# A change to a kernel

A Trainium2 kernel in raw Bass. Each change is traced through the code before it is run; then its result is given, and at the end why.

## The inputs

From the reference program:

~~~python
D_MODEL = 1024
BATCH = 1
SEQ = 1024
DEPTH = 1
GRID_W = 64
CTX_LEN = 256
HY_WIDTH = D_MODEL // 4
NA_HEAD_DIM = 64
NA_WIDTH = D_MODEL // 2
NA_HEADS = NA_WIDTH // NA_HEAD_DIM
LRU_WIDTH = D_MODEL // 4
LRU_BLOCKS = 4
MIX_WIDTH = HY_WIDTH + NA_WIDTH + LRU_WIDTH
IN_WIDTH = 3 * HY_WIDTH + 3 * NA_WIDTH + 2 * LRU_WIDTH
HY_ORDER = 2
HY_SHORT_CONV = 3
HY_BANDS = 16
HY_EMB = 2 * HY_BANDS + 1
HY_FILTER_HIDDEN = 64
HY_FAST_DECAY = 0.3
HY_SLOW_DECAY = 1.5
HY_DECAY_TARGET = 1e-2
NA_WIN_ROWS = 8
NA_WIN_COLS = 16
NA_COL_BLOCK = 16
NA_KEY_COLS = 32
LRU_CONV = 4
LRU_C = 8.0
D_FF = -(-8 * D_MODEL // (3 * 256)) * 256
RMS_EPS = 1e-6
NEG_INF = -1e30
kernel_name = 'hybrid_hyena_natten_rglru_diffusion_block'
~~~

The reference program's inputs, by name, type and shape:

~~~text
x: float32 [1, 1024, 1024]
c: float32 [1, 1024]
ctx: float32 [1, 256, 1024]
c_ctx: float32 [1024]
ada_w: float32 [1, 1024, 6144]
ada_b: float32 [1, 6144]
g_mix_pre: float32 [1, 1024]
g_mix_post: float32 [1, 1024]
g_ffn_pre: float32 [1, 1024]
g_ffn_post: float32 [1, 1024]
w_in: float32 [1, 1024, 2816]
w_out: float32 [1, 1024, 1024]
hy_conv_w: float32 [1, 3, 768]
hy_conv_b: float32 [1, 768]
hy_f_w1: float32 [1, 33, 64]
hy_f_b1: float32 [1, 64]
hy_f_w2: float32 [1, 64, 64]
hy_f_b2: float32 [1, 64]
hy_f_w3: float32 [1, 64, 1024]
hy_f_freq: float32 [1, 2, 64]
hy_bias: float32 [1, 2, 256]
na_rpb: float32 [1, 8, 15, 31]
lru_conv_w: float32 [1, 4, 256]
lru_conv_b: float32 [1, 256]
lru_wa: float32 [1, 2, 4, 64, 64]
lru_ba: float32 [1, 2, 256]
lru_wi: float32 [1, 2, 4, 64, 64]
lru_bi: float32 [1, 2, 256]
lru_lam: float32 [1, 2, 256]
ffn_w_gu: float32 [1, 1024, 5632]
ffn_w_down: float32 [1, 2816, 1024]
~~~

## The kernel

This version passes the check below. Parts that the changes do not touch are left out, as marked.

~~~python
import math
from contextlib import ExitStack
import numpy as np
import concourse.bass as bass
from concourse import mybir
F32 = mybir.dt.float32
F32R = mybir.dt.float32r
ALU = mybir.AluOpType
ACT = mybir.ActivationFunctionType
AX = mybir.AxisListType.X
ds = bass.ds
P = 128
D = 1024
SEQ = 1024
CTX = 256
KT = D // P
HALF = 512
GRID_W = 64
ROWS = SEQ // GRID_W
HY = D // 4
HEADS = 8
DH = 64
WIN_R, WIN_C = 8, 16
FF = 2816
FT = FF // P
ALL = CTX + SEQ
# ... lines 27 to 29 left out
TWO_PI_HEAD = 6.28125
TWO_PI_REST = 2.0 * math.pi - TWO_PI_HEAD
# ... lines 32 to 44 stand in the diff
M_LAST = (2, 3, 0, 1, 4, 5, 6, 7)
FEATS = (18, 19, 20, 21) + tuple(range(6)) + tuple(range(10, 18)) + tuple(range(6, 10))
# ... lines 47 to 50 left out
    for fi in range(2, len(FEATS)):
# ... lines 52 to 54 left out
FIRST = [min(j for j, job in enumerate(JOBS) if job[0] == fi) for fi in range(len(FEATS))]
LAST = [max(j for j, job in enumerate(JOBS) if job[0] == fi) for fi in range(len(FEATS))]
# ... lines 57 to 61 left out
ACT_ONLY = 20
RSQ2 = math.sqrt(0.5)
# ... lines 64 to 76 stand in the diff
    a = np.arange(P)
    th = np.stack([np.pi * (((8 * a[:, None] + b) * (2 * a[None, :] + 1)) % 4096) / 2048 for b in range(RAD)])
    ftab = np.stack([np.cos(th), -np.sin(th)], 2)
# ... lines 80 to 82 left out
    tt = t.astype(np.float32) / np.float32(SEQ)
    bands = np.arange(1, 17, dtype=np.float32)
    ang = np.float32(2 * math.pi) * tt[:, None] * bands[None, :]
    z = np.concatenate([tt[:, None], np.cos(ang), np.sin(ang)], 1).astype(np.float32).T
    deltas = np.abs(np.linspace(math.log(1e-2) / 0.3, math.log(1e-2) / 1.5, HY, dtype=np.float32))
    decay = np.exp(-tt[:, None] * deltas[None, :]).astype(np.float32)
    mask = []
    for rb, kind, _ in TABLES:
        kc0, w = KIND_COLS[kind]
        cb = (0, 1, 3)[kind]
        r, c = np.divmod(np.arange(P), 16)
        r, c = rb * 8 + r, cb * 16 + c
        r0, c0 = np.clip(r - WIN_R // 2, 0, ROWS - WIN_R), np.clip(c - WIN_C // 2, 0, GRID_W - WIN_C)
        kr, kc = 4 * rb + np.arange(KROWS), kc0 + np.arange(w)
        ok_r = (kr[None] >= r0[:, None]) & (kr[None] < r0[:, None] + WIN_R)
        ok_c = (kc[None] >= c0[:, None]) & (kc[None] < c0[:, None] + WIN_C)
        ok = (ok_r[:, :, None] & ok_c[:, None, :]).reshape(P, 3, 4, w).transpose(0, 1, 3, 2)
# ... lines 100 to 110 stand in the diff
KROWS = 12
KIND_COLS = ((0, 24), (8, 32), (40, 24))
# ... lines 113 to 130 left out
def program(nc, A, out):
    ctx = ExitStack()
    with ctx:
# ... lines 134 to 138 left out
        P_HY, P_Q, P_KV, P_XG, H_, S_, SM = 24576, 49152, 65536, 116736, 124928, 157696, 206848
        arena = nc.alloc_sbuf_tensor("arena", [P, 212832 // 4], F32)
        raw = at("raw", 0, [2, D])
        w_hi = at("w_hi", 8192, [2, D], F32R)
        w_lo = at("w_lo", 16384, [2, D], F32R)
# ... lines 144 to 149 left out
        ha_hi = at("ha_hi", H_, [KT, ALL], F32R)
        ha_lo = at("ha_lo", H_ + 40960, [KT, ALL], F32R)
        xm = at("xm", H_ + 40960, [KT, ALL])
        eo = at("eo", P_HY, [RAD, 2, 2 * HY])
        eo_lo = at("eo_lo", P_HY, [RAD, 2, 2 * HY], F32R)
        eo_hi = at("eo_hi", 57344, [RAD, 2, 2 * HY], F32R)
        kev = at("kev", 106496, [2, 2, 2 * HY])
        ktmp = at("ktmp", 122880, [2 * HY])
# ... lines 158 to 162 left out
        hb_row = [at("hb_row0", H_ + 8192, [2 * HY], F32R), at("hb_row1", H_ + 3072, [2 * HY], F32R)]
        one_row = at("one_row", H_ + 18432, [P], F32R)
# ... lines 165 to 170 left out
        h2f = at("h2f", H_ + 10240, [HALF])
        w3s = at("w3s", H_ + 12288, [2, 2, HY])
        w3eo = at("w3eo", H_ + 16384, [2, 2, HY])
# ... lines 174 to 298 left out
        ps = ctx.enter_context(nc.psum_tensor("ps", [P, 8, 512], F32))
# ... lines 300 to 306 left out
        ks_out = [sem(f"ks_out{r}") for r in range(2)]
        spec = nc.dram_tensor("spec", (2, RAD, P, 2, HY), F32, kind="Internal").ap()
        lraw_ld = [sem("lraw_ld0"), sem("lraw_ld1")]
        lfree = [sem("lfree0"), sem("lfree1")]
        lhi, llo, ljob, x_r, k_bias, e_lod, v_ed = [sem(n) for n in ("lhi", "llo", "ljob", "x_r", "k_bias", "e_lod", "v_ed")]
        kraw_ld = [sem("kraw_ld0"), sem("kraw_ld1")]
        khi, klo, kjob, kv_rd, kv_ok, k_acc, e_hi, e_lo, x_lod = [
            sem(n) for n in ("khi", "klo", "kjob", "kv_rd", "kv_ok", "k_acc", "e_hi", "e_lo", "x_lod")]
# ... lines 315 to 324 left out
        k_ps, k_abs, k_eo, k_fix, kc_ok = [sem(n) for n in ("k_ps", "k_abs", "k_eo", "k_fix", "kc_ok")]
        amix_ok = sem("amix_ok")
        x_sq, x_rs, x_sqrt, x_n, x_tp, x_mod, x_hi, x_lo = [sem("x_" + n) for n in ("sq", "rs", "sqrt", "n", "tp", "mod", "hi", "lo")]
# ... lines 328 to 341 left out
        n_rc, N_RC0 = f1_ps, 8
        n_rb, N_RB0 = f1_cp, 8
# ... lines 344 to 356 stand in the diff
        tl_ok, TL_OK0 = x_mod, 24
# ... lines 358 to 373 stand in the diff
        p1_d = nc.dram_tensor("p1_d", (FT, P, HALF), F32, kind="Internal").ap()
        cg_d = nc.dram_tensor("cg_d", (FT, P, HALF), F32, kind="Internal").ap()
# ... lines 376 to 380 left out
        w_in = A["w_in"][0].rearrange("(k p) n -> p k n", p=P)
        w_out = A["w_out"][0].rearrange("(k p) n -> p k n", p=P)
        w_gu = A["ffn_w_gu"][0].rearrange("(k p) n -> p k n", p=P)
# ... lines 384 to 392 left out
        def first_rows(o):
            first, second = (0, 8) if o else (24, 32)
# ... lines 395 to 404 left out
        def lat_pieces(j):
# ... lines 406 to 419 left out
            row, end = max(a - CTX, 0) // GRID_W, (z - CTX) // GRID_W
# ... lines 421 to 430 left out
        def value_tiles(g):
            bank = ps[:, 4 + g % 4, :]
# ... lines 433 to 449 left out
        def _(sp):
            sp.dma_start(rowsC[0:1, :].rearrange("p (a n) -> p a n", a=2), A["hy_f_b1"].unsqueeze(1).broadcast_to([1, 2, 64])).then_inc(id_ld, 16)
            sp.dma_start(rowsC[1:2, :].rearrange("p (a n) -> p a n", a=2), A["hy_f_b2"].unsqueeze(1).broadcast_to([1, 2, 64])).then_inc(id_ld, 16)
            sp.dma_start(rowsC[2:4, :].rearrange("p (a n) -> p a n", a=2), A["hy_f_freq"][0].unsqueeze(1).broadcast_to([2, 2, 64])).then_inc(id_ld, 16)
            sp.dma_start(ident[:], A["ident"]).then_inc(id_ld, 16)
# ... lines 455 to 466 left out
            sp.dma_start(selc[:], A["selc"]).then_inc(par_ld, 16)
            sp.dma_start(ones[:], A["ones"]).then_inc(par_ld, 16)
            def raw_dma(b, J, src, nk=KT, first=False):
                if not first:
                    sp.wait_ge(lo_done, J - 1)
                sp.dma_start(raw[:, b, 0:nk * P].rearrange("p (k n) -> p k n", n=P), src).then_inc(raw_ld[b], 16)
# ... lines 473 to 485 left out
            def lat_raw(fi):
                if fi >= 2:
                    sp.wait_ge(llo, fi - 1)
                f = FEATS[fi]
                sp.dma_start(raw[:, fi % 2, :].rearrange("p (k n) -> p k n", n=P), w_in[:, :, f * P:(f + 1) * P]).then_inc(lraw_ld[fi % 2], 16)
            sp.dma_start(hrow[0:1, :], A["hy_bias"].rearrange("a o c -> a (o c)")).then_inc(par_ld, 16)
# ... lines 492 to 498 stand in the diff
            k_raw(1)
            for q in range(4):
                sp.dma_start(ada0[q][:], ada[:, :, q * HALF:(q + 1) * HALF]).then_inc(mix_ld[q], 16)
            def x_dma(n):
# ... lines 503 to 514 stand in the diff
                x_dma(n)
            sp.wait_ge(k_eo, 2 * RAD)
            x_dma(9)
            sp.wait_ge(ada_mm, 2)
# ... lines 519 to 545 stand in the diff
                for d in range(2):
                    for c in range(2):
                        for e in range(2):
                            sp.dma_start(l_w[64 * e:64 * e + 64, g * 4 + d * 2 + c, :], A[name][0, d, 2 * c + e]).then_inc(lw_ld, 16)
            for fi in range(2, 4):
                lat_raw(fi)
            sp.wait_ge(rz_ld, 16)
            sp.dma_start(rpad[:, 4:19, 8:39], A["na_rpb"][0]).then_inc(rp_ld, 16)
# ... lines 554 to 563 left out
            def fft_filter(o):
                for j in range(RAD):
                    dst = kf1[:, j] if o else kf0[0][:, j] if j < 6 else kf0[1][:, j - 6]
                    sp.dma_start(dst, spec[o, j]).then_inc(kspec_ld[o], 16)
# ... lines 568 to 594 left out
            sp.dma_start(mask[:], A["mask"]).then_inc(mask_ld, 16)
# ... lines 596 to 725 left out
        def _(act):
            def split(J, half, b):
                act.wait_ge(raw_ld[b], half * 16 + 16)
                if not isinstance(J, int) or J >= 2:
                    act.wait_ge(job_done, J - 1)
                act.activation(w_hi[:, b, :], raw[:, b, :], ACT.Copy).then_inc(hi_done, 1)
# ... lines 732 to 744 left out
            act.dma_start(zf[0:33, :], A["zfeat"]).then_inc(flt_ld, 16)
            act.dma_start(w12[0:33, 0, :], A["hy_f_w1"][0]).then_inc(flt_ld, 16)
            for j in range(2):
                act.dma_start(w12[64 * j:64 * j + 64, 1, :], A["hy_f_w2"][0]).then_inc(id_ld, 16)
            for j in range(2):
                act.dma_start(w3s[64 * j:64 * j + 64].rearrange("p o x c -> p (o x c)"), A["hy_f_w3"][0]).then_inc(dec_ld, 16)
            act.dma_start(dec[:], A["decay"]).then_inc(dec_ld, 16)
            stats_dma(6)
            stats_dma(7)
            for layer, dst in ((0, h1), (1, h2f)):
# ... lines 755 to 762 left out
            act.activation(lam[:, 1, :], lam[:, 0, :], ACT.Exp, scale=-1.0).then_inc(lam_a, 1)
# ... lines 764 to 770 stand in the diff
            mean_square(7)
            def filter_head(k):
                act.activation(eo_hi[:, k].rearrange("p x c -> p (x c)"), eo[:, k].rearrange("p x c -> p (x c)"), ACT.Copy).then_inc(e_hi, 1)
            def magnitudes(t):
# ... lines 775 to 780 left out
                act.activation(kabs[t % 2][:], eo[:, TILE[t]], ACT.Abs).then_inc(k_abs, 1)
# ... lines 782 to 790 left out
            def mod_rows(ch):
# ... lines 792 to 796 left out
                act.activation(arow[:, ch % 2, :], ps[:, 6 - 2 * (ch % 2), :], ACT.Copy).then_inc(arow_ok, 1)
            def head_of(J):
                split(J, J // 2, J % 2)
            def normalise(n):
                if n >= 8:
                    act.wait_ge(late_ld[n - 8], 16)
                else:
                    act.wait_ge(x_ld[n % 6], 16 * (n // 6 + 1))
                act.activation(xin_all(n), xin_all(n), ACT.Copy, scale=rx[:, n:n + 1]).then_inc(x_n, 1)
            def input_heads(G, half):
                a, z = TURNS[G]
                for k in range(4 * half, 4 * half + 4):
# ... lines 809 to 818 stand in the diff
            mean_square(8)
            for n in range(4):
                mean_square(n)
            act.wait_ge(k_bias, 1)
            spectrum_copy(0)
            k_head(2)
# ... lines 825 to 830 left out
            act.activation(rx[:], rx[:], ACT.Sqrt).then_inc(x_sqrt, 1)
# ... lines 832 to 864 stand in the diff
                pieces = lat_pieces(j)
                for i, (dst, src, scale) in enumerate(pieces):
                    ins = act.activation(dst, src, ACT.Copy, scale=scale)
# ... lines 868 to 892 left out
            def channels_in(c):
                act.wait_ge(c_tp, c + 1)
                act.activation(p_hy[:, c, :], ps[:, 4 + 2 * (c % 2):6 + 2 * (c % 2), :].rearrange("p a n -> p (a n)"),
                               ACT.Copy).then_inc(c_ev, 1)
            def second_in(o, i):
# ... lines 898 to 907 stand in the diff
                act.wait_ge(ks_out[r], 256)
            def by_block(ap, rb):
                return ap[:, rb * HALF:(rb + 1) * HALF].rearrange("p (r b c) -> p b r c", b=4, c=16)
            def key_heads(hp):
# ... lines 912 to 914 left out
                act.activation(kh[b][:], p_kv[:, hp, :], ACT.Copy).then_inc(kh_ok, 1)
                for rb in range(2):
                    ins = act.activation(qh[b][:, 4 * rb:4 * rb + 4].rearrange("p b (r c) -> p b r c", c=16), by_block(p_q[:, hp, :], rb), ACT.Copy)
# ... lines 918 to 963 left out
            def mix_head(k):
                if 2 <= k < 6:
                    act.wait_ge(ot_free, 8 * (k - 1))
                act.activation(hm_hi[k][:], mix_src(k, 0), ACT.Copy).then_inc(m_hi, 1)
            for g in VALUES_ACT:
                act.wait_ge(v_tp, g + 1)
                dst, src = value_tiles(g)
                act.activation(dst, src, ACT.Copy).then_inc(v_ev, 1)
# ... lines 972 to 1118 left out
            for n, m in enumerate(M_LAST[1::2]):
# ... lines 1120 to 1123 left out
                act.activation(yd[:, m, :], ps[:, m, :], ACT.Copy).then_inc(y0_a, 1)
            def x1_columns(q):
                act.wait_ge(t_tp, q + 1)
                act.activation(x1t[:, q, :], ps[:, 4 + 2 * (q % 2):6 + 2 * (q % 2), :].rearrange("p a b -> p (a b)"), ACT.Copy).then_inc(t_ev, 1)
            def down_out(k):
# ... lines 1129 to 1134 left out
                act.activation(ydg[:, k % 2, :], ps[:, 2 + k % 2, :], ACT.Copy, scale=gffn[:, k:k + 1]).then_inc(dn_free, 1)
            act.activation(arec[:, 0, :], ones[:, 0:2], ACT.Sqrt)
            act.wait_ge(a1_lo, A1_LO0 + FT)
# ... lines 1138 to 1153 left out
        def _(pool):
            def rest(i, J0, b):
                pool.wait_ge(hi_done, i * 2 + (J0 + b + 1))
                pool.tensor_tensor(w_lo[:, b, :], raw[:, b, :], w_hi[:, b, :].bitcast(F32), ALU.subtract).then_inc(lo_done, 1)
# ... lines 1158 to 1161 left out
            def lat_rest(fi):
# ... lines 1163 to 1166 left out
                    pool.wait_ge(llo, fi)
                pool.wait_ge(lhi, fi + 1)
# ... lines 1169 to 1184 stand in the diff
            k_rest(0)
            for n, k in enumerate(TILE):
                if n not in DVE_SPLIT:
                    pool.wait_ge(k_abs, n + 1)
                    pool.wait_ge(e_hi, n + 1)
                    pool.tensor_tensor(eo_lo[:, k].rearrange("p x c -> p (x c)"), eo[:, k].rearrange("p x c -> p (x c)"),
                                       eo_hi[:, k].bitcast(F32).rearrange("p x c -> p (x c)"), ALU.subtract).then_inc(e_lo, 1)
            k_rest(1)
# ... lines 1193 to 1201 stand in the diff
            lat_rest(1)
            input_rests(2, 1)
            for fi in range(2, len(FEATS)):
                lat_rest(fi)
            def key_rests(hp):
                b = hp % 2
                pool.wait_ge(kh_ok, 2 * hp + 1)
                for a in range(0, ALL, ALL // 4):
                    part = slice(a, a + ALL // 4)
# ... lines 1211 to 1254 left out
            def pair_rest(u, r):
                src = raw2[:, u % 2, 1, HALF:D] if r == 3 else (s3, s2, s1, None, s4)[r][:]
                pool.wait_ge(wh_ok, WH_OK0 + NP * u + r + 1)
                pool.tensor_tensor(wlo[r][:], src, whi[r][:].bitcast(F32), ALU.subtract).then_inc(wl_ok, 1)
# ... lines 1259 to 1272 left out
        def _(dve):
# ... lines 1274 to 1328 left out
            def window_taps(p, x):
                dve.wait_ge(k_ps, 2 * p + x + 1)
                for e in range(2):
                    k = TILE[2 * p + e]
                    dve.tensor_tensor(eo[:, k, x].rearrange("p (o c) -> p o c", o=2),
                                      ps[:, 2 * e + x, :].rearrange("p (o c) -> p o c", o=2),
                                      dec[:, k:k + 1, :].broadcast_to([P, 2, HY]), ALU.mult).then_inc(k_eo, 1)
# ... lines 1336 to 1339 left out
            dve.nop().then_inc(lam_d, 1)
# ... lines 1341 to 1345 left out
            dve.nop().then_inc(k_fix, 1)
# ... lines 1347 to 1365 left out
            dve.wait_ge(k_eo, 4 * RAD // 2)
            link(dve.tensor_copy(one_row[0:1, :], ones[0:1, :]))
            dve.wait_ge(k_acc, RAD)
# ... lines 1369 to 1371 left out
            dve.tensor_tensor(hb_row[1][0:1, :], hrow[0:1, :], hb_row[0][0:1, :].bitcast(F32), ALU.subtract).then_inc(k_bias, 1)
            dve.tensor_scalar(nrow[0:1, :], ps[0:1, 5, :], float(SEQ), None, ALU.mult).then_inc(nrow_ok, 1)
# ... lines 1374 to 1393 left out
            def modulate(G, half):
                a, z = TURNS[G]
                cond = 0 if G else 1
                ks = range(4 * half, 4 * half + 4)
                for k in ks:
# ... lines 1399 to 1425 stand in the diff
            link(dve.tensor_scalar(amix[:], mod[:, 8:16, :], 1.0, None, ALU.add))
# ... lines 1427 to 1437 stand in the diff
                dve.wait_ge(ljob, j + 1)
                for dst, src, scale in lat_pieces(j):
                    ins = dve.tensor_scalar(dst, src, scale, None, ALU.mult)
# ... lines 1441 to 1447 stand in the diff
                link(dve.tensor_scalar(u[:], xr, w(2), colB[:, 32 + c:33 + c], ALU.mult, ALU.add))
                for k, sh in ((0, -2), (1, -1), (3, 1)):
# ... lines 1450 to 1453 left out
                dve.nop().then_inc(l_conv, 1)
            def lru_inner(c):
# ... lines 1456 to 1461 left out
                dve.nop().then_inc(l_dve, 1)
# ... lines 1463 to 1468 left out
            def lru_forward(q):
                link(dve.tensor_tensor_scan(l_h[:], l_a[0][:], l_i[0][:], 0.0, ALU.mult, ALU.add))
                dve.nop().then_inc(l_done, 1)
# ... lines 1472 to 1476 left out
            def lru_join(q, acts):
# ... lines 1478 to 1482 left out
                dve.nop().then_inc(l_done, 1)
            def short_conv(c):
# ... lines 1485 to 1492 left out
                dve.nop().then_inc(c_ok, 1)
# ... lines 1494 to 1499 left out
            def first_stage(o, lists):
                for part in range(2):
# ... lines 1502 to 1509 left out
                    dve.nop().then_inc(f1_ev, 1)
                    dve.wait_ge(dchain, link.n)
                    dve.nop().then_inc(f1_ev, 1)
            def later_stages(x, free, sign, signal=None):
# ... lines 1514 to 1528 left out
                y0, y4, A, B, S, R = a1, e0, d1, f0, d3, e1
# ... lines 1530 to 1755 left out
            def input_rests(j):
                for r in range(4):
                    dve.wait_ge(th_ok, TH_OK0 + NP * j + r + 1)
                    dve.tensor_tensor(t_lo[r][:, j, :], tsum[:, j % 2, r, :], t_hi[r][:, j, :].bitcast(F32), ALU.subtract).then_inc(tl_ok, 1)
                dve.wait_ge(th_ok, TH_OK0 + NP * j + 5)
                dve.scalar_tensor_tensor(t_lo[4][:, j, :], u1[:, 4 + j, :], mod[:, 28 + j, 0:1], t_hi[4][:, j, :].bitcast(F32),
                                         ALU.add, ALU.subtract).then_inc(tl_ok, 1)
# ... lines 1763 to 1861 left out
            dve.nop().then_inc(n_sum, 1)
# ... lines 1863 to 1868 left out
            dve.nop().then_inc(n_fin, 1)
            for k in range(1, KT - 1):
                dve.wait_ge(y_sq, k + 1)
                link(dve.tensor_tensor(nrm[:], sqf[:] if k == 1 else nrm[:], sq[:, k % 2, :], ALU.add))
                dve.nop().then_inc(y_add, 1)
# ... lines 1874 to 1883 left out
            dve.nop().then_inc(n_sum, 1)
# ... lines 1885 to 1897 left out
        def _(pe):
# ... lines 1899 to 1919 left out
            for j in range(2):
                jj = slice(64 * j, 64 * j + 64)
                ins = pe.matmul(ps[jj, 5, :], w12[jj, 1, :], h1[jj, :], start=True, stop=True)
# ... lines 1923 to 1926 left out
            def taps(p, x):
# ... lines 1928 to 1983 stand in the diff
                    pe.transpose(ps[:, 5, b:b + 1], nrow[0:1, b * P:(b + 1) * P], ident[0:1, 0:1])
# ... lines 1985 to 1998 left out
            def turn_input(G, half):
                a, z = TURNS[G]
                pe.wait_ge(amix_ok, 1)
                pe.wait_ge(x_n, z)
                for k in range(4 * half, 4 * half + 4):
                    if G or half:
                        pe.wait_ge(x_mod, KT * G + k - 3)
                    for n in range(a, z):
                        ins = pe.transpose(ps[:, 4 + k % 4, (n - a) * P:(n - a + 1) * P], xin_cols(n, k), ident[:])
                    ins.then_inc(x_tp, 1)
            pe.wait_ge(k_e, 1)
            pe.wait_ge(f_sin, 2)
            for p in range(RAD // 2):
# ... lines 2012 to 2014 left out
            for t in range(RAD // 2):
                filter_norm(t)
# ... lines 2017 to 2045 stand in the diff
                        pe.matmul(dst, w_hi[:, b, k * P:(k + 1) * P], x[:, k, a:z], start=k == 0 and n == 0, stop=False)
# ... lines 2047 to 2049 left out
                for k in range(KT):
                    ins = pe.matmul(dst, w_lo[:, b, k * P:(k + 1) * P], ha_hi[:, k, a:z], start=False, stop=k == KT - 1)
# ... lines 2052 to 2064 left out
            def turn_channels(c):
# ... lines 2066 to 2070 left out
                for t in range(RAD):
                    bank = 4 + 2 * (c % 2) + t // 4
                    ins = pe.transpose(ps[:, bank, (t % 4) * P:(t % 4 + 1) * P], conv[:, c % 2, t::RAD], ident[:])
                ins.then_inc(c_tp, 1)
            def forward(o, part):
                pe.wait_ge(tab_ld, 16 * (4 * o + part + 1))
                for i in (2 * part, 2 * part + 1):
# ... lines 2078 to 2084 left out
                    for e, b in enumerate(PAIRS[i]):
                        for r in range(2):
                            ins = pe.matmul(ps[:, 2 + (2 * i) % 6 + e, r * HY:(r + 1) * HY], tabs[:, 2 * (i % 2) + e, r, :],
                                            p_hy[:, 2 * o:2 * o + 2, b * P:(b + 1) * P], start=True, stop=True)
                    ins.then_inc(f1_ps, 1)
            def inverse(o, part, v):
                pe.wait_ge(tab_ld, 16 * (4 * o + part + 3))
                pe.wait_ge(c_ev, 6 if o else 4)
                for i in (2 * part, 2 * part + 1):
                    pe.wait_ge(v_ok, 3 * o + min(i, 2) + 1)
                    for e, b in enumerate(PAIRS[i]):
                        for r in range(2):
# ... lines 2097 to 2103 stand in the diff
                        pe.wait_ge(l_gate, 24)
                    for c in TURN_AT[j]:
# ... lines 2106 to 2108 left out
                    forward(*FORWARD_AT[j])
                if j in INVERSE_AT:
# ... lines 2111 to 2116 stand in the diff
                    lru_gates(GATES_AFTER[j])
            def scores(n):
# ... lines 2119 to 2138 left out
            for g in range(18):
# ... lines 2140 to 2143 left out
                if g - 4 in VALUES_ACT:
                    pe.wait_ge(v_ev, VALUES_ACT.index(g - 4) + 1)
                elif g >= 4:
                    pe.wait_ge(v_ed, VALUES_DVE.index(g - 4) + 1)
# ... lines 2148 to 2427 left out
~~~

## The check

Each version is built for the chip and then run in the instruction-level simulator with its race detector on. The run must end, and the outputs must be finite and agree with the reference within bounds. A version can fail by a data race, a semaphore race, a deadlock, NaN or inf, wrong values, a read of memory that it has not written, or a refusal by the build. The simulator fills memory that was never written with NaN and refuses most reads of bytes that still belong to an earlier tile.

## Change 1, to the kernel above

~~~diff
--- before.py
+++ after.py
@@ -32,13 +32,16 @@
 J_OUT, J_PRE = 0, 16
 E_OUT = 0
 RAD = 8
-TAPS = ((0, 0), (1, 2), (1, 0), (1, 3), (1, 1), (0, 3), (0, 1), (0, 2))
-TILE = tuple(4 * par + i for par, i in TAPS)
+TAPS = ((0, 0), (0, 1), (2, 0), (2, 1), (1, 0), (1, 1), (3, 0), (3, 1))
+TILE = tuple(2 * r + j for r, j in TAPS)
+PLACE, BANK = TILE + TILE[4:], (0, 0, 1, 1, 2, 2, 2, 2, 3, 3, 3, 3)
 DVE_SPLIT = (3, 6, 7)
 SQUARES = (6, 7, 8, 0, 1, 2, 3, 9, 4, 5)
-PART = (1, 0, 1, 0, 1, 0, 0, 1)
+PART = (1, 0, 1, 0)
+TABLE, ODD_TABLE, TABLE_DONE = (0, 2, 3, 5), (1, 1, 4, 4), (3, 7, 8, 11, 15, 16)
+FIRST_TILES, SECOND_TILES = ((0, 4), (7, 3)), ((2, 6), (5, 1))
 TURNS = ((0, 2), (2, 6), (6, 10))
-PLUS, MINUS = (0, 7, 1, 6), (4, 3, 5, 2)
+RESTS_POOL = ((0, 1, 2), (0, 1, 2), (0, 2))
 J_DN = J_PRE + FT
 J_D2 = J_DN + FT
 NP = 5
@@ -64,13 +67,15 @@
 def host_tables():
     t = np.arange(SEQ)
     g = np.arange(P)
-    ktab = np.zeros((P, 4, 2, 2, 4, P))
-    for m in range(4):
-        f, sign = (256 * (m // 2) + g, 1.0) if m % 2 == 0 else (256 * (m // 2) + 255 - g, -1.0)
-        for par in range(2):
-            for i in range(4):
-                th = np.pi * (((256 * i + 2 * g + par)[:, None] * (2 * f + 1)[None, :]) % 4096) / 2048
-                ktab[:, m, 0, par, i], ktab[:, m, 1, par, i] = np.cos(th), -sign * np.sin(th)
+    ktab = np.zeros((P, 6, RAD, P))
+    for m in range(2):
+        f, s = (g, -1.0) if m == 0 else (255 - g, 1.0)
+        for i, (r, j) in enumerate(TAPS):
+            th = np.pi * (((512 * j + 4 * g + r)[:, None] * (2 * f + 1)[None, :]) % 4096) / 2048
+            ktab[:, 3 * m, i], ktab[:, 3 * m + 2, i] = s * np.sin(th), np.cos(th)
+            if r % 2:
+                q = 1.0 if r == 1 else -1.0
+                ktab[:, 3 * m + 1, i - 4], ktab[:, 3 * m + 1, i] = s * q * np.cos(th), -q * np.sin(th)
     selc = np.zeros((P, 2))
     for r in range(4):
         selc[32 * r, 0], selc[32 * r + 1, 1] = 1.0, 1.0
@@ -100,11 +105,11 @@
         mask.append(np.where(ok, 0.0, NEG).reshape(P, KROWS * w))
     mask = np.concatenate(mask, 1)
     return {
-        "ktab": np.ascontiguousarray(ktab.reshape(P, 8 * SEQ).astype(np.float32)),
+        "ktab": np.ascontiguousarray(ktab.reshape(P, 6 * SEQ).astype(np.float32)),
         "selc": np.ascontiguousarray(selc.astype(np.float32)),
         "ftab": np.ascontiguousarray(ftab.reshape(P, RAD * 2 * P).astype(np.float32)),
         "itab": np.ascontiguousarray(itab.reshape(P, RAD * 2 * P).astype(np.float32)), "zfeat": np.ascontiguousarray(z),
-        "decay": np.ascontiguousarray(decay.reshape(4, P, 2, HY).transpose(1, 2, 0, 3).reshape(P, KT, HY)),
+        "decay": np.ascontiguousarray(decay.reshape(2, P, 4, HY).transpose(1, 2, 0, 3).reshape(P, KT, HY)),
         "mask": np.ascontiguousarray(mask.astype(np.float32)), "ident": np.eye(P, dtype=np.float32),
         "ones": np.ones((P, P), np.float32),
     }
@@ -344,13 +349,13 @@
         raw2_ld, RAW2_LD0 = kspec_ld, 128
         pc_ld, PC_LD0 = g_ld, 256
         a_out, A_OUT0 = lraw_ld, 176
-        a0_ld, A0_LD0 = kraw_ld, 64
+        a0_ld, A0_LD0 = kraw_ld, 48
         a1_ld, A1_LD0 = x_ld[2:], 16
         p1_out, P1_OUT0 = ks_out, 256
         cg_out, CG_OUT0 = ada_ld, 256
         p1_ps, P1_PS0 = ljob, 54
         p1_ev, P1_EV0 = lhi, 22
-        c_eva, C_EVA0 = kv_rd, 8
+        c_eva, C_EVA0 = kv_rd, 12
         u_ok, U_OK0 = kv_ok, 8
         t_sum, T_SUM0 = k_eo, 16
         th_ok, TH_OK0 = x_hi, 24
@@ -358,16 +363,16 @@
         x1_out, X1_OUT0 = par_ld, 272
         x1_ld, X1_LD0 = flt_ld, 32
         s_ok, S_OK0 = v_ed, 12
-        wh_ok, WH_OK0 = khi, 8
-        wl_ok, WL_OK0 = klo, 8
-        prod, PROD0 = kjob, 8
+        wh_ok, WH_OK0 = khi, 6
+        wl_ok, WL_OK0 = klo, 6
+        prod, PROD0 = kjob, 16
         m_ev, M_EV0 = c_ok, 6
         gate_ok, GATE_OK0 = c_ev, 6
         a_ok, A_OK0 = tz_ok, 2
         a0_hi, A0_HI0 = e_hi, 8
         a0_lo, A0_LO0 = e_lod, 3
         a1_hi, A1_HI0 = l_gate, 24
-        a1_lo, A1_LO0 = x_lod, 12
+        a1_lo, A1_LO0 = x_lod, 8
         y0_ps, Y0_PS0 = i2_ps, 8
         y0_d, Y0_D0 = l_done, 4
         y0_a, Y0_A0 = l_act, 10
@@ -492,7 +497,7 @@
             def k_raw(n):
                 if n >= 2:
                     sp.wait_ge(klo, n - 1)
-                sp.dma_start(raw[:, n % 2, :], A["ktab"][:, (n - n % 2 + PART[n]) * SEQ:(n - n % 2 + PART[n] + 1) * SEQ]).then_inc(kraw_ld[n % 2], 16)
+                sp.dma_start(raw[:, n % 2, :], A["ktab"][:, n * SEQ:(n + 1) * SEQ]).then_inc(kraw_ld[n % 2], 16)
             sp.wait_ge(rz_ok, 1)
             sp.dma_start(rpad.rearrange("h r c -> h (r c)"), zpad[0:HEADS, :]).then_inc(rz_ld, 16)
             k_raw(0)
@@ -503,12 +508,12 @@
                 src, t = TILES[n]
                 landed = late_ld[n - 8] if n >= 8 else x_ld[n % 6]
                 sp.dma_start(xin_all(n), src[t * P:(t + 1) * P, :].rearrange("p (a c) -> p a c", a=2)).then_inc(landed, 16)
-            def spectrum_store(n):
+            def spectrum_store(n, second):
                 m, ri = n // 2, PART[n]
-                sp.wait_ge(kv_ok, n + 1)
-                for side, j in enumerate((PLUS[m], MINUS[m])):
+                sp.wait_ge(kv_ok, 2 * n + 1 + (second if n % 2 == 0 else not second))
+                for side, j in enumerate((SECOND_TILES if second else FIRST_TILES)[m]):
                     for o in range(2):
-                        sp.dma_start(spec[o, j, :, ri, :], kev[:, n % 2, side, o * HY:(o + 1) * HY]).then_inc(ks_out[n % 2], 16)
+                        sp.dma_start(spec[o, j, :, ri, :], kev[:, int(second), side, o * HY:(o + 1) * HY]).then_inc(ks_out[int(second)], 16)
             k_raw(2)
             sp.wait_ge(ada_mm, 1)
             for n in range(4):
@@ -519,27 +524,25 @@
             x_dma(4)
             x_dma(5)
             k_raw(3)
-            spectrum_store(0)
+            spectrum_store(0, False)
+            spectrum_store(0, True)
             sp.wait_ge(ada_mm, 4)
             x_dma(8)
             k_raw(4)
-            spectrum_store(1)
+            spectrum_store(1, True)
+            spectrum_store(1, False)
             k_raw(5)
-            spectrum_store(2)
-            k_raw(6)
-            spectrum_store(3)
-            k_raw(7)
+            sp.wait_ge(klo, 5)
+            lat_raw(0)
+            spectrum_store(2, False)
             sp.wait_ge(x_tp, KT)
             x_dma(6)
             x_dma(7)
-            spectrum_store(4)
-            sp.wait_ge(klo, 7)
-            lat_raw(0)
-            spectrum_store(5)
-            sp.wait_ge(klo, 8)
+            spectrum_store(2, True)
+            sp.wait_ge(klo, 6)
             lat_raw(1)
-            spectrum_store(6)
-            spectrum_store(7)
+            spectrum_store(3, True)
+            spectrum_store(3, False)
             for r in range(2):
                 sp.wait_ge(ks_out[r], 256)
             for g, name in enumerate(("lru_wa", "lru_wi")):
@@ -764,7 +767,7 @@
             def k_head(n):
                 act.wait_ge(kraw_ld[n % 2], 16 * (n // 2 + 1))
                 if n >= 2:
-                    act.wait_ge(kjob, n - 1)
+                    act.wait_ge(kjob, TABLE_DONE[n - 2])
                 act.activation(w_hi[:, n % 2, :], raw[:, n % 2, :], ACT.Copy).then_inc(khi, 1)
             k_head(0)
             mean_square(6)
@@ -809,10 +812,10 @@
                     act.wait_ge(x_mod, KT * G + k + 1)
                     act.activation(ha_hi[:, k, a * P:z * P], xm[:, k, a * P:z * P], ACT.Copy).then_inc(x_hi, 1)
             def spectrum_copy(n):
-                act.wait_ge(kjob, n + 1)
+                act.wait_ge(kjob, 4 * n + 1)
                 if n:
-                    act.wait_ge(kv_rd, n)
-                act.activation(ktmp[:], ps[:, 2 * (n % 2), :], ACT.Copy).then_inc(kc_ok, 1)
+                    act.wait_ge(kv_rd, 3 * n - (n % 2 == 0))
+                act.activation(ktmp[:], ps[:, 0, :], ACT.Copy).then_inc(kc_ok, 1)
             mod_rows(0)
             k_head(1)
             mod_rows(1)
@@ -832,33 +835,31 @@
             spectrum_copy(1)
             k_head(3)
             act.wait_ge(x_r, 1)
-            for n in range(4):
-                normalise(n)
+            normalise(0)
+            normalise(1)
+            k_head(4)
             spectrum_copy(2)
-            k_head(4)
+            normalise(2)
+            normalise(3)
             input_heads(0, 0)
+            k_head(5)
             normalise(4)
             normalise(5)
+            input_heads(0, 1)
+            normalise(8)
+            normalise(9)
             spectrum_copy(3)
-            k_head(5)
-            input_heads(0, 1)
-            spectrum_copy(4)
-            k_head(6)
             input_heads(1, 0)
             normalise(6)
             normalise(7)
-            spectrum_copy(5)
-            k_head(7)
             input_heads(1, 1)
-            normalise(8)
-            normalise(9)
             def lat_split(fi):
                 b = fi % 2
                 act.wait_ge(lraw_ld[b], 16 * (fi // 2 + 1))
                 if fi >= 2:
                     act.wait_ge(ljob, LAST[fi - 2] + 1)
                 else:
-                    act.wait_ge(kjob, 7 + fi)
+                    act.wait_ge(kjob, TABLE_DONE[4 + fi])
                 act.activation(w_hi[:, b, :], raw[:, b, :], ACT.Copy).then_inc(lhi, 1)
             def lat_out(j):
                 act.wait_ge(ljob, j + 1)
@@ -898,10 +899,8 @@
                 act.wait_ge(f1_ps, 4 * o + (4 if o and i == 2 else i + 1))
                 act.activation(rows(first_rows(o)[PAIRS[i][1]]), ps[:, 3 + (2 * i) % 6, :].rearrange("p (r c) -> p r c", r=2),
                                ACT.Copy).then_inc(f1_cp, 1)
-            spectrum_copy(6)
             lat_split(0)
             input_heads(2, 0)
-            spectrum_copy(7)
             lat_split(1)
             input_heads(2, 1)
             for r in range(2):
@@ -1169,16 +1168,17 @@
                 if fi >= 2:
                     pool.wait_ge(ljob, LAST[fi - 2] + 1)
                 else:
-                    pool.wait_ge(kjob, 7 + fi)
+                    pool.wait_ge(kjob, TABLE_DONE[4 + fi])
                 pool.tensor_tensor(w_lo[:, b, :], raw[:, b, :], w_hi[:, b, :].bitcast(F32), ALU.subtract).then_inc(llo, 1)
             def k_rest(n):
                 pool.wait_ge(khi, n + 1)
                 if n >= 2:
-                    pool.wait_ge(kjob, n - 1)
+                    pool.wait_ge(kjob, TABLE_DONE[n - 2])
                 pool.tensor_tensor(w_lo[:, n % 2, :], raw[:, n % 2, :], w_hi[:, n % 2, :].bitcast(F32), ALU.subtract).then_inc(klo, 1)
             def input_rests(G, half):
                 a, z = TURNS[G]
-                for k in range(4 * half, 4 * half + 4, 2):
+                for k in RESTS_POOL[G]:
+                    k += 4 * half
                     pool.wait_ge(x_hi, KT * G + k + 1)
                     pool.tensor_tensor(ha_lo[:, k, a * P:z * P], xm[:, k, a * P:z * P], ha_hi[:, k, a * P:z * P].bitcast(F32),
                                        ALU.subtract).then_inc(x_lo, 1)
@@ -1193,9 +1193,10 @@
             k_rest(2)
             k_rest(3)
             k_rest(4)
-            for n in range(3):
-                input_rests(n // 2, n % 2)
-                k_rest(5 + n)
+            input_rests(0, 0)
+            k_rest(5)
+            input_rests(0, 1)
+            input_rests(1, 0)
             input_rests(1, 1)
             lat_rest(0)
             input_rests(2, 0)
@@ -1399,27 +1400,49 @@
                     dve.wait_ge(x_tp, KT * G + k + 1)
                     dve.tensor_scalar(xm[:, k, a * P:z * P], ps[:, 4 + k % 4, 0:(z - a) * P], amix[:, k, cond:cond + 1],
                                       mod[:, k, cond:cond + 1], ALU.mult, ALU.add).then_inc(x_mod, 1)
-                for k in ks[1::2]:
-                    dve.wait_ge(x_hi, KT * G + k + 1)
-                    dve.tensor_tensor(ha_lo[:, k, a * P:z * P], xm[:, k, a * P:z * P],
-                                      ha_hi[:, k, a * P:z * P].bitcast(F32), ALU.subtract).then_inc(x_lod, 1)
-            def spectrum_out(n):
+            def modulate_rests(G, half):
+                a, z = TURNS[G]
+                for k in range(4):
+                    if k not in RESTS_POOL[G]:
+                        k += 4 * half
+                        dve.wait_ge(x_hi, KT * G + k + 1)
+                        dve.tensor_tensor(ha_lo[:, k, a * P:z * P], xm[:, k, a * P:z * P],
+                                          ha_hi[:, k, a * P:z * P].bitcast(F32), ALU.subtract).then_inc(x_lod, 1)
+            def even_classes(n):
                 dve.wait_ge(kc_ok, n + 1)
-                if n >= 2:
-                    dve.wait_ge(ks_out[n % 2], 64 * (n // 2))
-                dve.tensor_tensor(kev[:, n % 2, 0], ktmp[:], ps[:, 2 * (n % 2) + 1, :], ALU.add)
-                link(dve.tensor_tensor(kev[:, n % 2, 1], ktmp[:], ps[:, 2 * (n % 2) + 1, :], ALU.subtract))
+                dve.wait_ge(kjob, 4 * n + 2)
+                if n:
+                    dve.wait_ge(ks_out[0], 64 * n)
+                link(dve.tensor_tensor(kev[:, 0, 0], ktmp[:], ps[:, 1, :], ALU.add))
+                link(dve.tensor_tensor(ktmp[:], ktmp[:], ps[:, 1, :], ALU.subtract))
+                dve.nop().then_inc(kv_rd, 1)
+            def same_class(n):
+                dve.wait_ge(kjob, 4 * n + (4 if n % 2 else 3))
+                link(dve.tensor_tensor(kev[:, 0, 1], kev[:, 0, 0], ps[:, 2, :], ALU.subtract))
+                link(dve.tensor_tensor(kev[:, 0, 0], kev[:, 0, 0], ps[:, 2, :], ALU.add))
+                dve.nop().then_inc(kv_rd, 1)
+                dve.nop().then_inc(kv_ok, 1)
+            def other_class(n):
+                dve.wait_ge(kjob, 4 * n + (3 if n % 2 else 4))
+                if n:
+                    dve.wait_ge(ks_out[1], 64 * n)
+                link(dve.tensor_tensor(kev[:, 1, 0], ktmp[:], ps[:, 3, :], ALU.add))
+                link(dve.tensor_tensor(kev[:, 1, 1], ktmp[:], ps[:, 3, :], ALU.subtract))
                 dve.nop().then_inc(kv_rd, 1)
                 dve.nop().then_inc(kv_ok, 1)
             filter_scale()
-            spectrum_out(0)
+            even_classes(0)
+            same_class(0)
+            other_class(0)
             lam_series()
             dve.wait_ge(x_sq, 10)
             dve.tensor_scalar(rx[:], ssq[:], 1.0 / D, EPS, ALU.mult, ALU.add).then_inc(x_rs, 1)
             dve.wait_ge(x_sqrt, 1)
             link(dve.reciprocal(rx[:], rx[:]))
             dve.nop().then_inc(x_r, 1)
-            spectrum_out(1)
+            even_classes(1)
+            other_class(1)
+            same_class(1)
             dve.wait_ge(mod_done, 18)
             link(dve.tensor_tensor(mod[:, 0:16, :], ps[:, 7, 0:32].rearrange("p (a b) -> p a b", b=2),
                                    colA[:, 48:64].unsqueeze(2).broadcast_to([P, 16, 2]), ALU.add))
@@ -1427,11 +1450,24 @@
             link(dve.tensor_tensor(amix[:], amix[:], colA[:, 16:24].unsqueeze(2).broadcast_to([P, KT, 2]), ALU.mult))
             dve.nop().then_inc(amix_ok, 1)
             dve.nop().then_inc(mod_rd, 16)
-            spectrum_out(2)
-            for n in range(5):
-                modulate(n // 2, n % 2)
-                spectrum_out(3 + n)
+            even_classes(2)
+            modulate(0, 0)
+            same_class(2)
+            modulate_rests(0, 0)
+            modulate(0, 1)
+            other_class(2)
+            modulate_rests(0, 1)
+            modulate(1, 0)
+            even_classes(3)
+            modulate_rests(1, 0)
+            modulate(1, 1)
+            other_class(3)
+            same_class(3)
+            modulate_rests(1, 1)
+            modulate(2, 0)
+            modulate_rests(2, 0)
             modulate(2, 1)
+            modulate_rests(2, 1)
             for r in range(2):
                 dve.wait_ge(ks_out[r], 256)
             def lat_out(j):
@@ -1441,7 +1477,7 @@
                 ins.then_inc(lfree[0], 1)
             def lru_conv(c):
                 if c == 0:
-                    dve.wait_ge(x_lo, 12)
+                    dve.wait_ge(x_lo, 16)
                 dve.wait_ge(lfree[c], 3)
                 xr, u = p_kv[:, 8 + c, :], l_u[c]
                 w = lambda k: colB[:, 24 + 2 * k + c:25 + 2 * k + c]
@@ -1928,56 +1964,66 @@
                 if p:
                     pe.wait_ge(k_eo, 4 * p - 2 + 2 * x)
                 for e in range(2):
-                    par, i = TAPS[2 * p + e]
-                    jj = slice(64 * (i // 2), 64 * (i // 2) + 64)
-                    c0 = 256 * (i % 2) + par
-                    ins = pe.matmul(ps[:, 2 * e + x, :], h2f[jj, c0:c0 + 255:2], w3eo[jj, x].rearrange("p o c -> p (o c)"),
+                    r, j = TAPS[2 * p + e]
+                    jj = slice(64 * j, 64 * j + 64)
+                    ins = pe.matmul(ps[:, 2 * e + x, :], h2f[jj, r:r + 509:4], w3eo[jj, x].rearrange("p o c -> p (o c)"),
                                     start=True, stop=True)
                 ins.then_inc(k_ps, 1)
             def filter_norm(t):
                 pe.wait_ge(k_max, t + 1)
                 pe.matmul(ps[:, 5, :], ones[:], kmax[t % 4][:], start=t == 0, stop=t == RAD - 1).then_inc(k_acc, 1)
-            def spectrum(n):
-                x, r = n % 2, PART[n]
-                pe.wait_ge(khi, n + 1)
-                if n >= 2:
-                    pe.wait_ge(kv_rd, n - 1)
-                bank = lambda k: ps[:, 2 * x + k // 4, :]
-                def heads():
-                    for i, k in enumerate(TILE):
-                        if n == 0:
-                            pe.wait_ge(e_hi, i + 1)
-                        pe.matmul(bank(k), w_hi[:, x, k * P:(k + 1) * P], eo_hi[:, k, r, :], start=i < 2, stop=False)
-                    if r == 0:
-                        pe.wait_ge(k_bias, 1)
-                        for row in hb_row:
-                            pe.matmul(bank(0), one_row[0:1, :], row[0:1, :], start=False, stop=False)
-                def tap_rests(last):
-                    for i, k in enumerate(TILE):
-                        if n == 0:
-                            if i in DVE_SPLIT:
-                                pe.wait_ge(e_lod, DVE_SPLIT.index(i) + 1)
-                            else:
-                                pe.wait_ge(e_lo, i + 1 - sum(d < i for d in DVE_SPLIT))
-                        ins = pe.matmul(bank(k), w_hi[:, x, k * P:(k + 1) * P], eo_lo[:, k, r, :], start=False,
-                                        stop=last and k in (TILE[4], TILE[7]))
-                    return ins
-                def table_rests(last):
-                    pe.wait_ge(klo, n + 1)
-                    for k in TILE:
-                        ins = pe.matmul(bank(k), w_lo[:, x, k * P:(k + 1) * P], eo_hi[:, k, r, :], start=False,
-                                        stop=last and k in (TILE[4], TILE[7]))
-                    return ins
-                heads()
-                if n == 0:
-                    for t in range(RAD // 2, RAD):
-                        filter_norm(t)
-                    table_rests(False)
-                    ins = tap_rests(True)
-                else:
-                    tap_rests(False)
-                    ins = table_rests(True)
-                ins.then_inc(kjob, 1)
+            def tap_products(n, parts, w, taps_, first=False, last=False):
+                for i in parts:
+                    t = TABLE[n] if i < RAD else ODD_TABLE[n]
+                    c = i if i < RAD else i - RAD + 4 * (n % 2)
+                    ins = pe.matmul(ps[:, BANK[i], :], w[:, t % 2, c * P:(c + 1) * P], taps_[:, PLACE[i], PART[n], :],
+                                    start=first and i in (0, 2, 4, 8), stop=last and i in (1, 3, 7, 11))
+                return ins
+            def first_spectrum():
+                pe.wait_ge(khi, 1)
+                for i in range(RAD):
+                    pe.wait_ge(e_hi, i + 1)
+                    tap_products(0, (i,), w_hi, eo_hi, first=True)
+                for t in range(RAD // 2, RAD):
+                    filter_norm(t)
+                pe.wait_ge(klo, 1)
+                tap_products(0, range(RAD), w_lo, eo_hi)
+                for i in range(RAD):
+                    if i in DVE_SPLIT:
+                        pe.wait_ge(e_lod, DVE_SPLIT.index(i) + 1)
+                    else:
+                        pe.wait_ge(e_lo, i + 1 - sum(d < i for d in DVE_SPLIT))
+                    ins = tap_products(0, (i,), w_hi, eo_lo, last=True)
+                    if i in (1, 3, 7):
+                        ins.then_inc(kjob, 1)
+                other_products(0)
+            def even_products(n):
+                pe.wait_ge(khi, TABLE[n] + 1)
+                pe.wait_ge(kc_ok, n)
+                tap_products(n, (0, 1), w_hi, eo_hi, first=True)
+                if PART[n] == 0:
+                    pe.wait_ge(k_bias, 1)
+                    for row in hb_row:
+                        pe.matmul(ps[:, 0, :], one_row[0:1, :], row[0:1, :], start=False, stop=False)
+                pe.wait_ge(kv_rd, 3 * n - 2)
+                tap_products(n, (2, 3), w_hi, eo_hi, first=True)
+                tap_products(n, range(4), w_hi, eo_lo)
+                pe.wait_ge(klo, TABLE[n] + 1)
+                for c in range(2):
+                    tap_products(n, (2 * c, 2 * c + 1), w_lo, eo_hi, last=True).then_inc(kjob, 1)
+            def same_products(n):
+                pe.wait_ge(kv_rd, 3 * n - (n % 2))
+                tap_products(n, range(4, 8), w_hi, eo_hi, first=True)
+                tap_products(n, range(4, 8), w_hi, eo_lo)
+                tap_products(n, range(4, 8), w_lo, eo_hi, last=True).then_inc(kjob, 1)
+            def other_products(n):
+                pe.wait_ge(khi, ODD_TABLE[n] + 1)
+                if n:
+                    pe.wait_ge(kv_rd, 3 * n - (n % 2 == 0))
+                tap_products(n, range(8, 12), w_hi, eo_hi, first=True)
+                tap_products(n, range(8, 12), w_hi, eo_lo)
+                pe.wait_ge(klo, ODD_TABLE[n] + 1)
+                tap_products(n, range(8, 12), w_lo, eo_hi, last=True).then_inc(kjob, 1)
             def norm_columns():
                 pe.wait_ge(nrow_ok, 1)
                 for b in range(4):
@@ -2017,29 +2063,41 @@
             mod_sums(0)
             mod_sums(1)
             pe.wait_ge(k_eo, 2 * RAD)
-            spectrum(0)
+            first_spectrum()
             mod_columns(0)
             norm_columns()
             mod_columns(1)
             mod_sums(2)
             mod_sums(3)
-            spectrum(1)
+            even_products(1)
+            other_products(1)
+            same_products(1)
             mod_columns(2)
             mod_columns(3)
-            spectrum(2)
-            for n in range(5):
-                turn_input(n // 2, n % 2)
-                spectrum(3 + n)
-            turn_input(2, 1)
+            even_products(2)
+            turn_input(0, 0)
+            same_products(2)
+            turn_input(0, 1)
+            other_products(2)
+            turn_input(1, 0)
+            even_products(3)
+            turn_input(1, 1)
+            other_products(3)
+            same_products(3)
+            turn_input(2, 0)
             def lat_job(j, between=None):
                 fi, a, z = JOBS[j]
                 b = fi % 2
                 dst = ps[:, j % 2, 0:z - a]
                 if j >= 2:
                     pe.wait_ge(lfree[j % 2], j // 2)
+                elif j:
+                    pe.wait_ge(kv_rd, 10)
+                else:
+                    pe.wait_ge(kc_ok, 4)
                 if j < 6:
-                    pe.wait_ge(x_lo, 8 if z <= 6 * P else 12)
-                    pe.wait_ge(x_lod, 8 if z <= 6 * P else 12)
+                    pe.wait_ge(x_lo, 12 if z <= 6 * P else 16)
+                    pe.wait_ge(x_lod, 4 if z <= 6 * P else 8)
                 pe.wait_ge(lhi, fi + 1)
                 for k in range(KT):
                     for n, x in enumerate((ha_hi, ha_lo)):
@@ -2097,7 +2155,6 @@
                             ins = pe.matmul(ps[:, 4 + b % 4, e * HY:(e + 1) * HY], tabs[:, 2 * (i % 2) + e, r, :], fx[:, v[b][r], :],
                                             start=r == 0, stop=r == 1)
                     ins.then_inc(i2_ps, 1)
-            pe.wait_ge(kv_rd, 8)
             for j in range(len(JOBS)):
                 if j in TURN_AT:
                     if j == min(TURN_AT):
@@ -2111,6 +2168,10 @@
                     o, part = INVERSE_AT[j]
                     inverse(o, part, V_ROWS[o])
                 lat_job(j, (lambda: turn_channels(1)) if j == 22 else None)
+                if j == 0:
+                    turn_input(2, 1)
+                if j == 1:
+                    pe.wait_ge(kv_rd, 12)
                 if j in GATES_AFTER:
                     if j == 7:
                         pe.wait_ge(lw_ld, 256)
~~~

### Trace

1. The diff in order.
- Constants: `TAPS` becomes (r, j) with t = 512j+4g+r, `TILE` = 2r+j; `PLACE`, `BANK`, `TABLE`, `ODD_TABLE`, `TABLE_DONE`, tile pairs and `RESTS_POOL` are new.
- Host: `ktab` has 6 tables instead of 8; `decay` is reordered.
- Bases of `kraw_ld`, `kv_rd`, `khi`, `klo`, `kjob`, `x_lod` change.
- SP: `k_raw`, `spectrum_store` (`kev`, `ks_out`) and their order.
- ACT: `k_head`, `spectrum_copy` (bank 0, `ktmp`), order of `normalise` and `input_heads`.
- Pool: `k_rest`, `input_rests`, `lat_rest`.
- DVE: `even_classes`, `same_class`, `other_class`, `modulate_rests`, order; `lru_conv` waits `x_lo` 16.
- PE: `taps`, spectrum products in banks 0-3, `lat_job` waits, `turn_input(2, 1)` after job 0.

2. Tap layout. `h2f[jj, r:r + 509:4]` gives 128 columns, ending at 511 for r=3, on partitions 64j. `decay.reshape(2, P, 4, HY).transpose(1, 2, 0, 3)` lands at 2r+j, equal to `TILE`. t=0 stays at tile 0, partition 0. Consistent.

3. Are the signs right? For m=0 the base frequency is F=2g+1. Tile j holds f=256j+g, as the old pairs (0,4), (7,3) imply. Tile 2 adds 1024 to F, a phase tπ/2. Real part: r=1 gives −sin, r=3 gives +sin, matching `-q * np.sin(th)`. Imaginary: r=1 gives −cos, r=3 +cos, matching `s * q * np.cos(th)` with s=−1. r=2 flips sign, matching `ktmp` = bank 0 − bank 1. So (2, 6) fits plus and minus. For m=1 the base is −F (tile 7); a shift of 1024 gives tile 1 with real +sin for r=1, the opposite of the table, so plus is tile 5: `(5, 1)`. Imaginary: −cos wanted for tile 1, table +cos; again opposite. Column choice `i - RAD + 4 * (n % 2)` gives 0..3 for n even (imaginary, PART 1, cosine) and 4..7 for n odd. The bias row goes to bank 0, present with plus sign in every class. Values agree.

4. Table slots. Table 0 ends at `kjob` 3 (i==7), table 1 at `other_products(1)` = 7, table 2 at `same_products(1)` = 8, table 3 at 11, table 4 at `other_products(3)` = 15, table 5 at 16. That is `TABLE_DONE`. Table parity: n=1 uses slot 0 (table 2) and slot 1 (table 1); n=2 slots 1 and 0; n=3 slot 1 (5) and 0 (4). `lat_split(0)` on slot 0 waits 15, `lat_split(1)` 16. Raw slots: `lat_raw(0)` after `klo` 5, `lat_raw(1)` after `klo` 6.

5. PSUM banks against `kv_rd`. Increments: n=0 even 1, same 2, other 3; n=1 even 4, other 5, same 6; n=2 even 7, same 8, other 9; n=3 even 10, other 11, same 12. Bank 1 rewrite waits 3n−2 = 1, 4, 7: the even reads. Bank 2 waits 2, 6, 8: the same reads. Bank 3 waits 3, 5, 9: the other reads. Bank 0 waits `kc_ok` n: the ACT copy. Each is exact. `ktmp` is overwritten after 3, 5, 9, the `other_class` reads. DVE readiness: n=1 other at 7, same at 8; n=2 same 11, other 12; n=3 other 15, same 16, as PE issues them. Starts fall on i = 0, 2, 4, 8, one per bank, stops on 1, 3, 7, 11; one group per bank, so the bits described in the Trainium skill's "PSUM — Partial Sum Buffer" are not cleared under another group.

6. `kev`. `even_classes(n)` waits `ks_out[0]` 64n, `other_class(n)` `ks_out[1]` 64n; each store adds four times 16. Since a store cannot start before the next class is written, 64n means every earlier DMA is whole, the full count that "DMA: Bandwidth & Descriptors" asks for. `kv_ok`: n=1 other 3, same 4; store formula gives 3 for second, 4 for first. In these classes every DVE read of a prior DVE result follows a `link`, whose body is left out; the passing code relied on it for the same purpose.

7. Bases. Tables: 3 per parity = 48. `kv_rd` 12, `kv_ok` 8, `khi`/`klo` 6, `kjob` 16. `x_lo`: 6+6+4 = 16; `x_lod`: 2+2+4 = 8; after turns 0 and 1 they are 12 and 4, as `lat_job` waits. A reuse of `kc_ok` in a left-out line cannot be judged.

8. Is there a cycle? PE stops first at `other_products(0)`, needing `khi` 2: `k_head(1)` follows only `mod_rows(0)`, fed by `mod_sums(0)` issued before `first_spectrum`. `even_products(2)` needs `khi` 4: `k_head(3)` waits `kjob` 7, earlier. `turn_input(0, 0)` needs two normalised tiles, ahead of `k_head(4)` (`kjob` 8). `same_products(2)` gives 11, releasing `k_head(5)` and, on Pool, `k_rest(5)` after `input_rests(0, 0)`. `turn_input(1, 0)` needs `x_n` 6: tiles 0-5 come first on ACT. `spectrum_copy(3)` needs `kjob` 13 from `even_products(3)`, which needs `klo` 6, and `kv_rd` 9, which DVE reaches before `even_classes(3)`. `ks_out[0]` 192 needs store (2, False), which SP reaches after `klo` 5; store (2, True) needs `x_tp` 8, from `turn_input(0, 1)`. `turn_input(2, 0)` needs `x_n` 10; tiles 8, 9 then 6, 7 are done, tile 6 loaded after `x_tp` 8. No circle.

9. Does `lat_job(0)` ahead of `turn_input(2, 1)` block? It needs `lhi` 1 and `llo` 1, both before the last turn's work, and `x_lo` 12, `x_lod` 4 if its z is at most 768. `JOBS` is left out; were z larger, PE would hang. The first job of three per feature (`lfree[c]` 3) over 1280 columns would normally be an early one. Output copies come after `modulate(2, 1)` on DVE and after `input_heads(2, 1)` on ACT, so they cannot overwrite tiles still to be transposed. Banks 0 and 1 are released by `kc_ok` 4 and `kv_rd` 10, banks 2 and 3 by `kv_rd` 12 after job 1.

10. Do the bias rows survive until `even_products(3)`? `hb_row` at H_+3072 and H_+8192 and `one_row` at H_+18432 lie in `ha_hi` rows 0, 1, 3, columns from 768 on, written only by `input_heads(2, 0)`. That waits `x_mod`, from `turn_input(2, 0)`, issued after `same_products(3)`; matmuls complete in program order per "TensorE: Matmul & The Clock Gate". Turns 0 and 1 touch columns below 768 only. Closed.

11. Weighing: counts, signs and order hold wherever lines are printed. The riskiest access is the reuse of banks 2 and 3 with swapped class order, closed by `pe.wait_ge(kv_rd, 3 * n - (n % 2))` and its companion. The remaining doubt is the unseen `JOBS[0]` and hidden aliases. The forecast is a pass.

Verdict before the run: it passes the check (chance of passing: 83 in 100).

### Result

The version passed the check. It also gave the right result on a Trainium2 chip.

## Why change 1 passed

A near version deadlocked:

~~~text
DeadlockException: Deadlock detected!
simulate(): machine quiescent with 48 timeline(s) still parked — deadlock:
  core 0 I-1502: parked on SemWait { wait: SyncWait { sync_type: semaphore, id: 140, ant_name: Some("kjob"), wait_mode: sem_ge_imm, wait_value: Some(25), wait_reg: None }, receive_overhead_ns: 4 }
  core 0 I-3344: parked on SemWait { wait: SyncWait { sync_type: semaphore, id: 129, ant_name: Some("lhi"), wait_mode: sem_ge_imm, wait_value: Some(1), wait_reg: None }, receive_overhead_ns: 8 }
  core 0 I-371: parked on SemWait { wait: SyncWait { sync_type: semaphore, id: 130, ant_name: Some("llo"), wait_mode: sem_ge_imm, wait_value: Some(1), wait_reg: None }, receive_overhead_ns: 0 }
[cut]
~~~

From that version to this one:

~~~diff
--- before.py
+++ after.py
@@ -350,5 +350,5 @@
         pc_ld, PC_LD0 = g_ld, 256
         a_out, A_OUT0 = lraw_ld, 176
-        a0_ld, A0_LD0 = kraw_ld, 64
+        a0_ld, A0_LD0 = kraw_ld, 48
         a1_ld, A1_LD0 = x_ld[2:], 16
         p1_out, P1_OUT0 = ks_out, 256
@@ -900,5 +900,4 @@
                 act.activation(rows(first_rows(o)[PAIRS[i][1]]), ps[:, 3 + (2 * i) % 6, :].rearrange("p (r c) -> p r c", r=2),
                                ACT.Copy).then_inc(f1_cp, 1)
-            spectrum_copy(6)
             lat_split(0)
             input_heads(2, 0)
~~~

It holds in part because every `kjob` wait fits the new count. PE raises `kjob` by 3 in `first_spectrum`, 1 in `other_products(0)`, then 4 in each of three rounds, ending at 16. The new `act.wait_ge(kjob, 4 * n + 1)` therefore suits only n = 0 to 3, whose values are 1, 5, 9 and 13. Calls kept from the eight-table loop were where it could most easily break.

The near version kept `spectrum_copy(6)` just before `lat_split(0)`. That call waits for 4·6+1 = 25, the `kjob` value in the message for I-1502. No spectrum increment reaches it, and the later reuse from `PROD0` 16 lies behind the stall. ACT runs its queue in order, so `lat_split(0)` never raises `lhi` to 1. Pool's `lat_rest(0)` and PE's job 0 both wait for that; the message does not say which is I-3344. `llo` then also stays at 0. I-371 is likely SP's `lat_raw(2)`, since PE's job 0 stops at `lhi` first.

The rule comes from the code and the message: a `wait_ge` above 0 needs a value that reachable increments reach or pass. In the passing version ACT goes straight to `lat_split(0)`, whose `kjob` wait is `TABLE_DONE[4]` = 15.

The trace in hindsight. The forecast was right. Steps 4, 5 and 8 decided it by recounting `kjob`, `kv_rd` and the issue order, but none asked whether a stale `spectrum_copy` with n above 3 was left on ACT.

Step 8 is false in "PE stops first at `other_products(0)`": `first_spectrum` earlier waits for `khi` 1, `e_hi` and `klo` 1. Its "follows only `mod_rows(0)`" is also false: `k_head(0)`, `mean_square(6)` and `mean_square(7)`, among others, precede `k_head(1)`.

Step 6 is false in "a store cannot start before the next class is written": a store waits for its own class. Its 64n count stands.

Step 9 guessed at `JOBS[0]`, and steps 6 and 7 left `link` and `kc_ok` reuse open. The pass shows that none of these breaks this version.

To carry over. When a change cuts the rounds of a loop and gives its wait a new formula, list every remaining call with its argument and compare each wait value with the last value that the increments reach.
